# A change to a kernel

A Trainium2 kernel in raw Bass. Each change is traced through the code before it is run; then its result is given, and at the end why.

## The inputs

From the reference program:

~~~python
D_MODEL = 1024
BATCH = 1
SEQ = 1024
DEPTH = 2
D_MIX = D_MODEL
EPS = 1e-5
ATTN_HEADS = 4
ATTN_QK_DIM = 64
ATTN_V_DIM = 2 * ATTN_QK_DIM
ATTN_WIDTH = ATTN_HEADS * ATTN_V_DIM
Q_BLOCK = 128
ROPE_THETA = 500000.0
ROT_DIM = ATTN_QK_DIM // 4
SC_WIDTH = 256
SC_CONV = 3
SSD_HEADS = 4
SSD_HEAD_DIM = 64
SSD_WIDTH = SSD_HEADS * SSD_HEAD_DIM
SSD_GROUPS = 2
SSD_STATE = 128
SSD_HEADS_PER_GROUP = SSD_HEADS // SSD_GROUPS
SSD_CONV = 3
SSD_CHUNK = 128
SSD_XBC = SSD_WIDTH + 2 * SSD_GROUPS * SSD_STATE
D_FF = 2816
FFN_CONV = 3
Q_COLS = ATTN_HEADS * 2 * ATTN_QK_DIM
K_COLS = Q_COLS
V_COLS = ATTN_WIDTH
_SEG = [Q_COLS, K_COLS, V_COLS, SC_WIDTH, SC_WIDTH, SC_WIDTH, SSD_WIDTH, SSD_XBC, SSD_HEADS, SSD_HEADS]
SPLITS = [int(v) for v in np.cumsum(_SEG)[:-1]]
IN_COLS = int(sum(_SEG))
kernel_name = "hymba_style_bidir_diffattn_shortconv_ssd"
F32 = jnp.float32
~~~

The reference program's inputs, by name, type and shape:

~~~text
x: float32 [1, 1024, 1024]
positions: int32 [1, 1024]
norm_mix_g: float32 [2, 1024]
w_in: float32 [2, 1024, 3336]
lam_q1: float32 [2, 64]
lam_k1: float32 [2, 64]
lam_q2: float32 [2, 64]
lam_k2: float32 [2, 64]
subln_g: float32 [2, 128]
sc_conv_w: float32 [2, 3, 256]
ssd_conv_w: float32 [2, 3, 768]
ssd_conv_b: float32 [2, 768]
ssd_dt_bias: float32 [2, 2, 4]
ssd_a_log: float32 [2, 2, 4]
ssd_d: float32 [2, 4]
ssd_norm_g: float32 [2, 256]
w_out: float32 [2, 1024, 1024]
norm_ffn_g: float32 [2, 1024]
w_up: float32 [2, 1024, 5632]
ffn_conv_w: float32 [2, 3, 5632]
ffn_conv_b: float32 [2, 5632]
w_down: float32 [2, 2816, 1024]
final_norm_g: float32 [1024]
~~~

## The kernel

This version passes the check below. Parts that the changes do not touch are left out, as marked.

~~~python
import math
from contextlib import ExitStack
import numpy as np
import concourse.bass as bass
from concourse import mybir
F32 = mybir.dt.float32
F32R = mybir.dt.float32r
I32 = mybir.dt.int32
ALU = mybir.AluOpType
ACT = mybir.ActivationFunctionType
AX_X = mybir.AxisListType.X
P = 128
HALF = 512
EPS = 1e-5
ROPE_THETA = 500000.0
RING = 6
RAW = 3
# ... lines 18 to 21 left out
def build(nc, x, positions, norm_mix_g, w_in, lam_q1, lam_k1, lam_q2, lam_k2, subln_g, sc_conv_w,
          ssd_conv_w, ssd_conv_b, ssd_dt_bias, ssd_a_log, ssd_d, ssd_norm_g, w_out,
          norm_ffn_g, w_up, ffn_conv_w, ffn_conv_b, w_down, final_norm_g, out):
    _, S, D = x.shape
    L = w_in.shape[0]
    KT = D // P
    TB = S // P
    DQK = lam_q1.shape[1]
    DV = subln_g.shape[1]
    HEADS = 4
    ROT = DQK // 4
    R2 = ROT // 2
    HC = 2 * HEADS
    SCW = sc_conv_w.shape[2]
    SCT = SCW // P
    SSDW = ssd_norm_g.shape[1]
    XT = SSDW // P
    XBCT = ssd_conv_w.shape[2] // P
    NH = ssd_d.shape[1]
    FF = w_down.shape[1]
    FT = FF // P
    CH = 2
    NCH = FT // CH
    assert (S, D, DQK, DV, KT, TB, SCT, XT, XBCT, NH) == (1024, 1024, 64, 128, 8, 8, 2, 2, 6, 4)
    assert FT % CH == 0
    COL_Q, COL_K, COL_V, COL_SC = 0, HC * DQK, 2 * HC * DQK, 2 * HC * DQK + HEADS * DV
    COL_Z = COL_SC + 3 * SCW
    COL_XBC = COL_Z + SSDW
    COL_DT = COL_XBC + XBCT * P
# ... lines 51 to 56 stand in the diff
    DT_PANELS = (0, 1, 3, 4)
    F0_PANELS = (2, 5)
    P_F = 4
    P_G = P_F + 2 * len(F_TILES)
    P_OUT = P_G + KT * len(GROUPS)
    P_UP0 = P_OUT + 2 * KT
# ... lines 63 to 66 left out
    PANELS = P_DN + DNN
# ... lines 68 to 72 left out
    C_XW = C_G2 + KT
    C_XB = C_XW + 3 * XBCT
    C_SW = C_XB + XBCT
    C_NG = C_SW + 3 * SCT
    C_SUB = C_NG + XT
# ... lines 78 to 80 left out
    C_D = C_DTB + 2 * NH
# ... lines 82 to 84 left out
    LAM_INIT = [0.8 - 0.6 * math.exp(-0.3 * l) for l in range(L)]
    with ExitStack() as ctx:
        def sb(name, shape, dt=F32):
            return ctx.enter_context(nc.sbuf_tensor(name, shape, dt))
# ... lines 89 to 94 left out
        whi = [sb(f"whi{i}", [P, HALF], F32R) for i in range(RING)]
        wlo = [sb(f"wlo{i}", [P, HALF], F32R) for i in range(RING)]
        ident = sb("ident", [P, P])
        identr = sb("identr", [P, P], F32R)
        ones = sb("ones", [P, P])
        upto = sb("upto", [P, P])
        downto = sb("downto", [P, P])
        capf = sb("capf", [P, P])
        capb = sb("capb", [P, P])
        prm = sb("prm", [P, L, NPRM])
# ... lines 105 to 111 stand in the diff
        nmax = sb("nmax", [P, 2, 2])
        lsum = sb("lsum", [P, 2, 2])
# ... lines 114 to 119 stand in the diff
            def at(name, offset, shape, dt=F32):
                n = 4
# ... lines 122 to 126 left out
        h_at = region(base_h, 2 * KT * S * 4)
        a_at = region(base_a, 74 * KB)
        slab_a = sb("slab_a", [P, base_a - nc.sbuf_base + 74 * KB], mybir.dt.uint8)
        ahi = h_at("ahi", 0, [P, KT, S], F32R)
# ... lines 131 to 137 stand in the diff
        yc = a_at("yc", 48 * KB, [P, SCT, S])
# ... lines 139 to 148 stand in the diff
        seg = a_at("seg", 40 * KB, [P, 2, NH, P])
        erow = a_at("erow", 44 * KB, [P, 2, NH, P])
        xb_tok = [a_at(f"xb_tok{i}", (64 + 2 * i) * KB, [P, 4 * P]) for i in range(2)]
# ... lines 152 to 158 stand in the diff
        sqs = a_at("sqs", 40 * KB, [P, XT, S])
        acc = a_at("acc", 64 * KB, [P, S])
# ... lines 161 to 179 left out
        ps = ctx.enter_context(nc.psum_tensor("ps", [P, 8, HALF], F32))
        def pair(u):
            k = u % 4
            return ps[:, 2 * k:2 * k + 2, :].rearrange("p b n -> p (b n)")
        def pair(k):
            return ps[:, 2 * k:2 * k + 2, :].rearrange("p b n -> p (b n)")
        def half(k, h):
            return ps[:, 2 * k + h, :]
        class Count:
            def __init__(self, name, n, credit=0):
                self.sem, self.n, self.credit = ctx.enter_context(nc.semaphore(name)), n, credit
            def until(self, l, k):
                return l * self.n + k + self.credit
        s_raw = [sem(f"raw_loaded{i}") for i in range(RAW)]
        s_split = Count("panels_split", PANELS, RAW)
        s_hi = Count("panels_hi", PANELS)
        s_panel = Count("panels_used", PANELS, RING)
# ... lines 197 to 199 left out
        s_const = sem("constants_made")
# ... lines 201 to 263 left out
        s_g = Count("group_bank_ready", (TB - 1) * len(GROUPS))
        s_ge = Count("group_rows_stored", TB * len(GROUPS))
# ... lines 266 to 268 left out
        s_kl = Count("k_lo_ready", TB)
        s_kt = Count("k_transposed", TB)
        s_ks = Count("k_stack_ready", TB)
        ITS = HEADS * TB
        s_qh = Count("q_hi_split", ITS)
        s_ql = Count("q_lo_split", ITS)
        s_qt = Count("q_transposed", ITS, 2)
        s_qs = Count("q_stack_ready", ITS, 1)
        s_s = Count("scores_ready", 2 * ITS, 4)
        s_mx = Count("maxima_ready", 2 * ITS)
        s_e = Count("exps_ready", 2 * ITS, 2)
        s_rl = Count("sum_reciprocals_ready", ITS)
        s_cc = Count("mix_factor_ready", ITS)
        s_w = Count("weights_mixed", ITS, 2)
        s_wt = Count("weights_transposed", ITS, 2)
        s_we = Count("weights_key_major", ITS, 1)
# ... lines 285 to 293 stand in the diff
        s_res = Count("residual_added", KT)
        s_mr = Count("mlp_tile_scaled", 2 * FT)
# ... lines 296 to 300 left out
        s_mh = Count("mlp_hi_ready", FT)
        s_ml = Count("mlp_lo_ready", FT)
# ... lines 303 to 311 stand in the diff
                    period(hd, j + LAST)
            for j in range(TB):
                period(HEADS - 1, j + LAST)
        def exists(hd, j):
            return not isinstance(hd, int) or 0 <= hd * TB + j < ITS
        def hi_of(act, l, p, i=None, width=HALF):
            at = p if i is None else p + i * STEP
            loads = p // RAW + 1 if i is None else p // RAW + 1 + i * (STEP // RAW)
            act.wait_ge(s_raw[p % RAW], (l * (PANELS // RAW) + loads) * 16)
            act.wait_ge(s_panel.sem, s_panel.until(l, at - RING + 1))
            nc.scalar.activation(whi[p % RING][:, 0:width], raw[p % RAW][:, 0:width], ACT.Copy).then_inc(s_hi.sem, 1)
# ... lines 323 to 347 left out
        def _(sp):
# ... lines 349 to 375 left out
            w_out_t = w_out.rearrange("l (k p) n -> l p k n", p=P)
            w_up_t = w_up.rearrange("l (k p) n -> l p k n", p=P)
            def load(l, dst, src, p, i=None, also=False):
                sp.wait_ge(s_split.sem, s_split.until(l, (p if i is None else p + i * STEP) - RAW + 1 + also))
                sp.dma_start(dst, src).then_inc(s_raw[p % RAW], 16)
            def one(ap, l):
                return ap[bass.ds(l, 1)].rearrange("l p k n -> (l p) k n")
            def dt_slot(p):
                return raw[p % RAW][:, 0:16].rearrange("p (k n) -> p k n", n=8)
            def tiles_slot(p):
                return raw[p % RAW][:, :].rearrange("p (k c) -> p k c", c=P)
# ... lines 387 to 389 left out
            def load_dn(l, q, p, chunk, i=None):
                src = w_down[bass.ds(l, 1), bass.ds(chunk * (CH * P) + (q % CH) * P, P),
                             (q // CH) * HALF:(q // CH + 1) * HALF].rearrange("l p n -> (l p) n")
                load(l, raw[p % RAW][:, :], src, p, i)
            with nc.sync.Fori(0, L) as l:
# ... lines 395 to 407 left out
                for n, (_, col) in enumerate(GROUPS):
                    for k in range(KT):
                        p = P_G + KT * n + k
                        dst = raw[p % RAW][:, :].rearrange("p (k n) -> p k n", k=1)
                        src = one(w_in_t[:, :, k:k + 1, col:col + HALF], l)
                        if col == k == 0:
                            sp.dma_start(dst, src).then_inc(s_raw[p % RAW], 16)
                            continue
                        load(l, dst, src, p, also=GROUPS[(n + 1) % len(GROUPS)][1] == 0 and k == KT - 1)
# ... lines 417 to 423 stand in the diff
                    for q in range(UPN):
                        load_up(l, q, P_BODY + q, i + 1, i)
# ... lines 426 to 429 left out
            for p in range(LOOKAHEAD):
                sp.wait_ge(s_split.sem, s_split.until(L, p - RAW + 1))
                src = (w_in_t[0, :, 0:2, COL_DT:COL_DT + 8] if p in DT_PANELS else
                       w_in_t[0, :, 0:4, COL_XBC:COL_XBC + P])
                sp.dma_start((dt_slot if p in DT_PANELS else tiles_slot)(p), src).then_inc(s_raw[p % RAW], 16)
            sp.dma_start(fg_row[:, :], final_norm_g.partition_broadcast(P)).then_inc(s_fg, 16)
            for b in range(TB):
                sp.wait_ge(s_row, b + 1)
                sp.dma_start(out[0, b * P:(b + 1) * P, :], o_row[b % 2][:, :]).then_inc(s_out[b % 2], 16)
            for i in range(2):
                sp.wait_ge(s_out[i], 16 * (TB // 2))
        N_SETUP = 16 * (L * (4 + 7 + 4 + 2 + NH) + 1)
        @block.gpsimd
        def _(pool):
            g = nc.gpsimd
            g.memset(ident[:, :], 0.0).then_inc(s_const, 1)
            g.memset(ones[:, :], 1.0).then_inc(s_const, 1)
# ... lines 447 to 453 stand in the diff
                                         (capf, capf, -1e30, 1), (capb, capb, -1e30, -1)):
                g.affine_select(out=dst[:, :], in_=src[:, :], compare_op=ALU.is_ge, fill=fill, base=0,
                                pattern=[[sign, P]], channel_multiplier=-sign).then_inc(s_const, 1)
            def power(c_in, c_out, l, k, n, dst=None):
                pool.wait_ge(c_in.sem, c_in.until(l, k))
                g.tensor_tensor((rstd if dst is None else dst)[:, 0:n], small[:, 0:n], minus_half[:, 0:n],
                                ALU.pow).then_inc(c_out.sem, 1)
            def rotary(l, n, rows, b):
                v = rows[:, b, :].rearrange("p (h d) -> p h d", d=DQK)
                t1, t2 = v[:, :, 0:R2], v[:, :, R2:ROT]
                c = cosT[:, b:b + 1, :].broadcast_to([P, HC, R2])
                s = sinT[:, b:b + 1, :].broadcast_to([P, HC, R2])
                if n or b:
                    pool.wait_ge(s_rb.sem, s_rb.until(l, TB * n + b))
                pool.wait_ge(s_ge.sem, s_ge.until(l, TB * (n + 1) + b + 1))
                g.tensor_tensor(rot[:, 0, :, :], t1, c, ALU.mult)
                g.tensor_tensor(rot[:, 1, :, :], t2, s, ALU.mult)
                g.tensor_tensor(rot[:, 2, :, :], t2, c, ALU.mult)
                g.tensor_tensor(rot[:, 3, :, :], t1, s, ALU.mult).then_inc(s_ra.sem, 1)
                pool.wait_ge(s_ra.sem, s_ra.until(l, TB * n + b + 1))
                g.tensor_tensor(t1, rot[:, 0, :, :], rot[:, 1, :, :], ALU.subtract)
                g.tensor_tensor(t2, rot[:, 2, :, :], rot[:, 3, :, :], ALU.add).then_inc(s_rb.sem, 1)
            pool.wait_ge(s_aset, 3)
            with nc.gpsimd.Fori(0, L) as l:
                power(s_ms, s_rs, l, 1, TB, rs)
                for t in range(SCT):
# ... lines 480 to 482 left out
                    g.tensor_tensor(yc[:, t, :], yc[:, t, :], row, ALU.mult).then_inc(s_ss.sem, 1)
                    pool.wait_ge(s_ss.sem, s_ss.until(l, 3 * t + 1))
                    g.tensor_tensor(yc[:, t, :], yc[:, t, :], row, ALU.mult).then_inc(s_ss.sem, 1)
# ... lines 486 to 504 stand in the diff
        def _(act):
            a = nc.scalar
# ... lines 507 to 510 left out
            def operand_hi(k, gain):
                a.activation(ahi[:, k, :], xT[:, k, :], ACT.Copy, scale=gain).then_inc(s_hh.sem, 1)
            def store_rs_row(l, n, k):
                act.wait_ge(s_nb.sem, s_nb.until(l, n + 1))
                a.activation(rs_row[:, :], pair(k), ACT.Copy).then_inc(s_nr.sem, 1)
            def col(c):
                return pc[:, c:c + 1]
# ... lines 518 to 523 left out
            for l in range(L):
                a_log = prm[:, l, C_A:C_A + 2 * NH]
                last = a.activation(a_log, a_log, ACT.Exp)
# ... lines 527 to 539 left out
            with nc.scalar.Fori(0, L) as l:
# ... lines 541 to 596 left out
                for c in range(TB):
# ... lines 598 to 608 left out
                    for n in slot_tiles(c):
                        kind, t, _ = F_TILES[n]
                        if kind == "c":
                            act.wait_ge(s_panel.sem, s_panel.until(l, P_F + 2 * n + 2))
                            act.wait_ge(s_nr2.sem, s_nr2.until(l, 1))
                            a.activation(yc[:, t, :], pair(f_pair(n)), ACT.Copy).then_inc(s_sa.sem, 1)
                for n, (kind, _) in enumerate(GROUPS):
                    for k in range(KT):
                        ahead(hi_of, act, l, P_G + KT * n + k)
# ... lines 618 to 634 stand in the diff
                        act.wait_ge(s_rb.sem, s_rb.until(l, TB + b + 1))
                        if b >= 2:
                            act.wait_ge(s_kt.sem, s_kt.until(l, b - 1))
                        a.activation(ksp[b % 2][:, :, 0, :], k_tok[:, b, :].rearrange("p (h d) -> p h d", d=DQK),
# ... lines 639 to 650 stand in the diff
                    act.wait_ge(s_rl.sem, s_rl.until(l, it + 1))
                    r0 = rlsum[:, j % 4, 0:1]
                    a.activation(o_tok[:, j % TB, bass.ds(hd * DV + j // TB * DV, DV)], ps[:, 7, 0:DV], ACT.Copy,
                                 scale=r0).then_inc(s_oe.sem, 1)
                    a.activation(osq[:, :], ps[:, 7, 0:DV], ACT.Square, scale=r0,
                                 accum_out=ssq[:, bass.ds(it, 1)]).then_inc(s_os.sem, 1)
                def exps(hd, j):
                    it = hd * TB + j
                    act.wait_ge(s_w.sem, s_w.until(l, it - 1))
                    for c in range(2):
                        act.wait_ge(s_mx.sem, s_mx.until(l, 2 * it + c + 1))
                        a.activation(E[:, j % 2, c, :], pair(c), ACT.Exp, bias=nmax[:, j % 2, c:c + 1],
                                     accum_out=lsum[:, j % 2, c:c + 1]).then_inc(s_e.sem, 1)
                def store_weights(hd, j):
                    it = hd * TB + j
                    act.wait_ge(s_wt.sem, s_wt.until(l, it + 1))
# ... lines 667 to 672 stand in the diff
                    if exists(hd, p - 3):
                        head_output(hd, p - 3)
                    if exists(hd, p + 1):
# ... lines 676 to 691 stand in the diff
                    if n < KT - 1:
                        act.wait_ge(s_res.sem, s_res.until(l, n + 1))
                        square_tile(l, KT + n)
                act.wait_ge(s_panel.sem, s_panel.until(l, P_UP0))
                for k in range(KT):
# ... lines 697 to 699 left out
                    operand_hi(k, col(C_G2 + k))
# ... lines 701 to 749 left out
        def _(dve):
            v = nc.vector
            links = [0]
            def link(ins, value=None):
                links[0] += 1
                ins.then_inc(s_dlink, 1)
                dve.wait_ge(s_dlink, links[0])
            def col(c):
                return pc[:, c:c + 1]
            def add_squares(l, k):
                src = (sq, sq2)[k % 2]
# ... lines 761 to 770 left out
            def diagonals(l, n, c_rs, c_dg, dst, count, factor=rstd):
                dve.wait_ge(c_rs.sem, c_rs.until(l, n + 1))
                for b in range(count):
                    last = v.tensor_scalar(dst(b), ident[:, :], factor[:, b:b + 1], None, ALU.mult)
# ... lines 775 to 780 left out
            def operand_lo(l, k, gain):
                dve.wait_ge(s_hh.sem, s_hh.until(l, k + 1))
                n = k % KT
                v.scalar_tensor_tensor(out=alo[:, n, :], in0=xT[:, n, :], scalar=gain, in1=ahi[:, n, :].bitcast(F32),
                                       op0=ALU.mult, op1=ALU.subtract).then_inc(s_hl.sem, 1)
            def scale_tile(k, c_out):
                v.tensor_tensor(pair(k), pair(k), rs_row[:, :], ALU.mult).then_inc(c_out.sem, 1)
            def taps(l, dst, src, w0, w2, c_mid, c_end, k):
                v.scalar_tensor_tensor(out=dst[:, 1:S], in0=src[:, 0:S - 1], scalar=w0, in1=dst[:, 1:S],
                                       op0=ALU.mult, op1=ALU.add).then_inc(c_mid.sem, 1)
                dve.wait_ge(c_mid.sem, c_mid.until(l, k))
                v.scalar_tensor_tensor(out=dst[:, 0:S - 1], in0=src[:, 1:S], scalar=w2, in1=dst[:, 0:S - 1],
                                       op0=ALU.mult, op1=ALU.add).then_inc(c_end.sem, 1)
# ... lines 794 to 800 stand in the diff
            v.tensor_tensor(lamp[:, :, :, :], lamv[:, 0:4:2, :, :], lamv[:, 1:4:2, :, :], ALU.mult).then_inc(s_dlink, 1)
            links[0] += 1
            dve.wait_ge(s_dlink, links[0])
            v.tensor_reduce(lams[:, :, :], lamp[:, :, :, :], AX_X, ALU.add).then_inc(s_dset, 1)
            dve.wait_ge(s_pset, 2 * 3 + 1)
            for l in range(L):
                at = 0
                for i, n in enumerate((4 * FT, 4 * FT, C_LAM - C_G1)):
# ... lines 809 to 815 stand in the diff
            for l in range(L):
                a_row = prm[:, l, C_A:C_A + 2 * NH]
                link(v.tensor_scalar(a_row, a_row, -1.0, None, ALU.mult))
            dve.wait_ge(s_aset, 2)
            for l in range(L):
                m = prm[:, l, C_LAM:C_LAM + 1]
                link(v.tensor_tensor(m, lams[:, 1, l:l + 1], lams[:, 0, l:l + 1], ALU.subtract))
                link(v.tensor_scalar(m, m, -LAM_INIT[l], None, ALU.add))
# ... lines 824 to 840 left out
            with nc.vector.Fori(0, L) as l:
# ... lines 842 to 967 left out
                for c in range(TB):
# ... lines 969 to 978 left out
                    for g in range(XT):
                        cT = xbc[:, 4 + g:5 + g, c * P:(c + 1) * P].unsqueeze(1).broadcast_to([P, 2, 2, P])
                        e4 = erow[:, :, 2 * g:2 * g + 2, :]
                        last = v.tensor_tensor(e4, e4, cT, ALU.mult)
# ... lines 983 to 988 left out
                    for h in range(NH):
                        last = v.tensor_scalar(seg[:, 0, h, :], seg[:, 0, h, :], DT[:, c, h:h + 1], None, ALU.mult)
                    last.then_inc(s_mf.sem, 1)
                    dve.wait_ge(s_mf.sem, s_mf.until(l, c + 1))
                    for h in range(NH):
                        last = v.scalar_tensor_tensor(out=seg[:, 0, h, :], in0=seg[:, 1, h, :],
# ... lines 995 to 999 left out
                    for g in range(XT):
                        gram = ps[:, 2, g * P:(g + 1) * P].unsqueeze(1).broadcast_to([P, 2, P])
                        m = seg[:, 0, 2 * g:2 * g + 2, :]
                        last = v.tensor_tensor(m, gram, m, ALU.mult)
# ... lines 1004 to 1009 left out
                for p in range(P_G, P_OUT):
                    ahead(lo_of, dve, l, p)
                    if p == P_G + KT:
                        dve.wait_ge(s_ysum.sem, s_ysum.until(l, 1))
                        v.tensor_scalar(small[:, 0:XT * TB], ps[:, 7, 0:XT * TB], 1.0 / P, EPS, ALU.mult,
                                        ALU.add).then_inc(s_yms.sem, 1)
                        diagonals(l, 0, s_yrs, s_ydg, lambda b: sqs[:, b // TB, (b % TB) * P:(b % TB + 1) * P], XT * TB)
                    if p == P_G + 2 * KT:
                        for g in range(XT):
# ... lines 1019 to 1025 stand in the diff
                                    ALU.subtract).then_inc(s_kl.sem, 1)
                def q_hi(hd, j):
                    it = hd * TB + j
                    dve.wait_ge(s_qt.sem, s_qt.until(l, it - 1))
# ... lines 1030 to 1035 stand in the diff
                        v.tensor_reduce(nmax[:, j % 2, c:c + 1], pair(c), AX_X, ALU.max,
                                        negate=True).then_inc(s_mx.sem, 1)
                def mix_weights(hd, j):
                    it = hd * TB + j
                    dve.wait_ge(s_e.sem, s_e.until(l, 2 * it + 2))
                    dve.wait_ge(s_os.sem, s_os.until(l, it - 3))
                    v.reciprocal(rlsum[:, j % 4, :], lsum[:, j % 2, :]).then_inc(s_rl.sem, 1)
                    dve.wait_ge(s_rl.sem, s_rl.until(l, it + 1))
                    v.scalar_tensor_tensor(out=mix[:, j % 2:j % 2 + 1], in0=lsum[:, j % 2, 0:1],
                                           scalar=rlsum[:, j % 4, 1:2], in1=col(C_LAM), op0=ALU.mult,
                                           op1=ALU.mult).then_inc(s_cc.sem, 1)
                    dve.wait_ge(s_cc.sem, s_cc.until(l, it + 1))
                    dve.wait_ge(s_wt.sem, s_wt.until(l, it - 1))
# ... lines 1049 to 1054 stand in the diff
                    if exists(hd, p + 1):
# ... lines 1056 to 1079 stand in the diff
                    dve.wait_ge(s_panel.sem, s_panel.until(l, P_OUT + 2 * n + 2))
                    v.tensor_tensor(xT[:, n, :], pair(n % 4), xT[:, n, :], ALU.add).then_inc(s_res.sem, 1)
                    if n:
                        add_squares(l, KT + n - 1)
                for k in range(KT):
                    if k == 2:
                        add_squares(l, 2 * KT - 1)
                    operand_lo(l, KT + k, col(C_G2 + k))
# ... lines 1088 to 1155 left out
        def _(pe):
            t = nc.tensor
            def k_tile(outs, w_hi, w_lo, xhi, xlo, first, last):
                for h in range(2):
                    t.matmul(outs[h], w_hi, xhi[:, h * HALF:(h + 1) * HALF], start=first, stop=False)
                for h in range(2):
                    t.matmul(outs[h], w_hi, xlo[:, h * HALF:(h + 1) * HALF], start=False, stop=False)
                for h in range(2):
                    mm = t.matmul(outs[h], w_lo, xhi[:, h * HALF:(h + 1) * HALF], start=False, stop=last)
                return mm
            def halves(k, rows=P):
                return [ps[0:rows, 2 * k + h, :] for h in range(2)]
# ... lines 1168 to 1178 left out
            def feature_tile(l, p, k, i=None, ready=None, between=()):
                for kt in range(KT):
                    if ready is not None:
                        pe.wait_ge(ready[0].sem, ready[0].until(l, ready[1] + kt + 1))
                    for at, work in between:
                        if at == kt:
                            work()
                    k_tile_of(l, p, k, kt, i)
# ... lines 1187 to 1192 left out
            def rs_broadcast(l, n):
                pe.wait_ge(s_dg.sem, s_dg.until(l, n + 1))
                for b in range(TB):
                    mm = t.matmul(pair((3, 1)[n])[:, b * P:(b + 1) * P], ones[:, :], sq[:, b * P:(b + 1) * P],
                                  start=True, stop=True)
                mm.then_inc(s_nb.sem, 1)
            pe.sem_inc(s_panel.sem, s_panel.credit)
            pe.sem_inc(s_qt.sem, s_qt.credit)
# ... lines 1201 to 1207 stand in the diff
                    t.transpose(ps[:, 3 * l + i, 0:n], stage[l][i][0:n, :], ident[0:n, 0:n]).then_inc(s_pset, 1)
            pe.wait_ge(s_dlink, 2)
            t.transpose(ps[:, 6, 0:TB], pos_f[:, :], ident[0:TB, 0:TB]).then_inc(s_pset, 1)
# ... lines 1211 to 1218 left out
            with nc.tensor.Fori(0, L) as l:
# ... lines 1220 to 1243 left out
                def mixed(first, last):
                    for u in range(first, last):
                        n, kt = MIXED + u // KT, u % KT
# ... lines 1247 to 1364 left out
                for n in range(len(GROUPS)):
                    for k in range(KT):
# ... lines 1367 to 1370 left out
                        for b in range(TB):
# ... lines 1372 to 1377 left out
                            if n and k == 0:
                                pe.wait_ge(s_ge.sem, s_ge.until(l, TB * (n - 1) + b + 1))
# ... lines 1380 to 1385 left out
                            xh, xl = ahi[:, k, b * P:(b + 1) * P], alo[:, k, b * P:(b + 1) * P]
                            w_h, w_l = whi[p % RING][:, :], wlo[p % RING][:, :]
                            t.matmul(ps[:, b, :], xh, w_h, start=k == 0, stop=False)
                            t.matmul(ps[:, b, :], xh, w_l, start=False, stop=False)
                            mm = t.matmul(ps[:, b, :], xl, w_h, start=False, stop=k == KT - 1)
# ... lines 1391 to 1410 stand in the diff
                        mm = t.transpose(ps[:, 6, n * P:(n + 1) * P].bitcast(F32R),
# ... lines 1412 to 1419 stand in the diff
                        for part in range(2):
                            for h in range(2):
                                mm = t.matmul(half(c, h), qT[j % 2][:, c, part, :],
                                              kst[:, bass.ds(hd * 2 + (j // TB * 2 + c), 1), h * HALF:(h + 1) * HALF]
                                              .rearrange("p a n -> p (a n)"), start=part == 0, stop=part == 1)
                        mm.then_inc(s_s.sem, 1)
                def turn_weights(hd, j):
                    it = hd * TB + j
                    pe.wait_ge(s_w.sem, s_w.until(l, it + 1))
                    pe.wait_ge(s_we.sem, s_we.until(l, it))
# ... lines 1430 to 1432 left out
                def weigh_v(hd, j):
                    it = hd * TB + j
# ... lines 1435 to 1441 left out
                def pe_period(hd, p):
                    if exists(hd, p + 1):
                        scores(hd, p + 1)
                    if exists(hd, p - 1):
                        turn_weights(hd, p - 1)
                    if exists(hd, p - 2):
# ... lines 1448 to 1464 stand in the diff
                    for n in range(4):
                        m = 4 * h + n
# ... lines 1467 to 1523 left out
~~~

## The check

Each version is built for the chip and then run in the instruction-level simulator with its race detector on. The run must end, and the outputs must be finite and agree with the reference within bounds. A version can fail by a data race, a semaphore race, a deadlock, NaN or inf, wrong values, a read of memory that it has not written, or a refusal by the build. The simulator fills memory that was never written with NaN and refuses most reads of bytes that still belong to an earlier tile.

## Change 1, to the kernel above

~~~diff
--- before.py
+++ after.py
@@ -51,6 +51,7 @@
     F_TILES = ([("xbc", t, COL_XBC + t * P) for t in range(XBCT)] + [("z", t, COL_Z + t * P) for t in range(XT)]
                + [(kind, t, COL_SC + n * SCW + t * P) for t in range(SCT) for kind, n in (("c", 1), ("h", 2), ("b", 0))])
     GROUPS = [("v", COL_V), ("q", COL_Q), ("k", COL_K)]
+    OUT_ORDER = (6, 7, 4, 5, 0, 1, 2, 3)
     MIXED = XBCT + XT
     SLOTS = [10, 6, 6, 6, 5, 5, 5, 5]
     assert len(SLOTS) == TB and sum(SLOTS) == (len(F_TILES) - MIXED) * KT
@@ -105,7 +106,7 @@
         pc = sb("pc", [P, NPRM])
         cosT = sb("cosT", [P, TB, R2])
         sinT = sb("sinT", [P, TB, R2])
-        small = sb("small", [P, 64])
+        small = sb("small", [P, 32])
         minus_half = sb("minus_half", [P, 32])
         rstd = sb("rstd", [P, 32])
         rs = sb("rs", [P, 2 * TB])
@@ -114,6 +115,8 @@
         rlsum = sb("rlsum", [P, 4, 2])
         mix = sb("mix", [P, 2])
         ssq = sb("ssq", [P, HEADS * TB])
+        eps_dv = sb("eps_dv", [P, 1])
+        srs = sb("srs", [P, 2])
         base_a = (nc.sbuf_base + 63) // 64 * 64
         KB = 1024
         def region(base, limit):
@@ -131,7 +134,8 @@
         alo = h_at("alo", 32 * KB, [P, KT, S], F32R)
         kst = h_at("kst", 32 * KB, [P, HC, S], F32R)
         E = h_at("E", 0, [P, 2, 2, S])
-        WT = [h_at(f"WT{i}", (20 + 4 * i) * KB, [P, TB, P]) for i in range(2)]
+        qsp = [h_at(f"qsp{i}", (16 + 2 * i) * KB, [P, 2, 2, 2, DQK], F32R) for i in range(2)]
+        qT = [h_at(f"qT{i}", (20 + 2 * i) * KB, [P, 2, 2, P], F32R) for i in range(2)]
         q_tok = a_at("q_tok", 0, [P, TB, HEADS * DV])
         v_tok = a_at("v_tok", 16 * KB, [P, TB, HEADS * DV])
         o_tok = q_tok
@@ -139,10 +143,8 @@
         ys = a_at("ys", 56 * KB, [P, XT, S])
         ksp = [a_at(f"ksp{i}", (64 + 4 * i) * KB, [P, HC, 2, DQK], F32R) for i in range(2)]
         k_tok = a_at("k_tok", 32 * KB, [P, TB, HC * DQK])
-        qsp = [a_at(f"qsp{i}", (32 + 2 * i) * KB, [P, 2, 2, 2, DQK], F32R) for i in range(2)]
-        qT = [a_at(f"qT{i}", (36 + 2 * i) * KB, [P, 2, 2, P], F32R) for i in range(2)]
         W = [a_at(f"W{i}", (40 + 4 * i) * KB, [P, S]) for i in range(2)]
-        yn = h_at("yn", 0, [P, HEADS, TB, P])
+        WT = [a_at(f"WT{i}", (64 + 4 * i) * KB, [P, TB, P]) for i in range(2)]
         xbc = a_at("xbc", 0, [P, XBCT, S])
         st = a_at("st", 24 * KB, [P, TB, XT, 2, P])
         cv = [a_at(f"cv{i}", (40 + 4 * i) * KB, [P, S]) for i in range(2)]
@@ -152,7 +154,7 @@
         xw = [a_at(f"xw{i}", (68 + 2 * i) * KB, [P, 2, NH, DQK]) for i in range(2)]
         dtT = a_at("dtT", 24 * KB, [8, S])
         rot = a_at("rot", 72 * KB, [P, 4, HC, R2])
-        osq = a_at("osq", 64 * KB, [P, P])
+        osq = a_at("osq", 72 * KB, [P, P])
         DW = TB * 2 * NH
         dtb_ = [a_at(f"dt{i}", 72 * KB + i * 4 * DW, [P, TB, 2 * NH]) for i in range(8)]
         DT_EXP, DT, DT_W, DT_DEC, DT_A, DT_CUM = (dtb_[i] for i in (2, 7, 0, 1, 4, 5))
@@ -285,9 +287,9 @@
         s_o = Count("head_product_ready", ITS, 2)
         s_oe = Count("head_output_stored", ITS, 1)
         s_os = Count("head_squares_summed", ITS, 4)
-        s_oms = Count("head_mean_squares_ready", 1)
-        s_ors = Count("head_rstd_ready", 1)
-        s_on = Count("heads_normed", HEADS)
+        s_hms = Count("head_block_eps_added", ITS)
+        s_hrs = Count("head_block_rstd_ready", ITS)
+        s_hn = Count("head_block_normed", ITS)
         s_ot = Count("heads_transposed", HEADS)
         s_yh = Count("outputs_hi_ready", KT)
         s_yl = Count("outputs_lo_ready", KT)
@@ -303,9 +305,10 @@
         s_dr = Count("down_tile_ready", NCH * (KT - 2))
         s_dn = Count("down_tile_added", NCH * KT, KT)
         STEP = UPN + DNN
+        EARLY = 3
         FIRST, LAST = -4, 3
         def pipeline(engine, period):
-            for p in range(FIRST, LAST):
+            for p in range(FIRST + EARLY, LAST):
                 period(0, p)
             with engine.Fori(0, HEADS - 1) as hd:
                 for j in range(TB):
@@ -417,7 +420,7 @@
                 for n in range(KT):
                     for h in range(2):
                         p = P_OUT + 2 * n + h
-                        load(l, tiles_slot(p), one(w_out_t[:, :, 4 * h:4 * h + 4, n * P:(n + 1) * P], l), p)
+                        load(l, tiles_slot(p), one(w_out_t[:, :, 4 - 4 * h:8 - 4 * h, n * P:(n + 1) * P], l), p)
                 for q in range(UPN):
                     load_up(l, q, P_UP0 + q, 0)
                 with nc.sync.Fori(0, NCH - 1) as i:
@@ -447,7 +450,8 @@
             g.memset(capf[:, :], 0.0).then_inc(s_const, 1)
             g.memset(capb[:, :], 0.0).then_inc(s_const, 1)
             g.memset(minus_half[:, :], -0.5).then_inc(s_const, 1)
-            pool.wait_ge(s_const, 5)
+            g.memset(eps_dv[:, :], EPS * DV).then_inc(s_const, 1)
+            pool.wait_ge(s_const, 6)
             g.affine_select(out=ident[:, :], in_=ident[:, :], compare_op=ALU.not_equal, fill=1.0, base=0,
                             pattern=[[-1, P]], channel_multiplier=1).then_inc(s_const, 1)
             for dst, src, fill, sign in ((upto, ones, 0.0, 1), (downto, ones, 0.0, -1),
@@ -486,19 +490,32 @@
                     pool.wait_ge(s_sc.sem, s_sc.until(l, 5 * t + 4))
                     g.tensor_tensor(yc[:, t, :], yc[:, t, :], row, ALU.mult).then_inc(s_ss.sem, 1)
                 power(s_yms, s_yrs, l, 1, XT * TB)
-                for n, rows in enumerate((q_tok, k_tok)):
-                    for b in range(TB):
-                        rotary(l, n, rows, b)
                 def q_lo(hd, j):
                     src = q_tok[:, j % TB, bass.ds(hd * DV + j // TB * DV, DV)].rearrange("p (c d) -> p c d", d=DQK)
                     pool.wait_ge(s_qh.sem, s_qh.until(l, hd * TB + j + 1))
                     g.tensor_tensor(qsp[j % 2][:, :, 1, :, :], src.unsqueeze(2).broadcast_to([P, 2, 2, DQK]),
                                     qsp[j % 2][:, :, 0, :, :].bitcast(F32), ALU.subtract).then_inc(s_ql.sem, 1)
+                def head_norm(hd, j):
+                    it = hd * TB + j
+                    o = o_tok[:, j % TB, bass.ds(hd * DV + j // TB * DV, DV)]
+                    pool.wait_ge(s_os.sem, s_os.until(l, it + 1))
+                    g.tensor_tensor(srs[:, 0:1], ssq[:, bass.ds(it, 1)], eps_dv[:, :], ALU.add).then_inc(s_hms.sem, 1)
+                    pool.wait_ge(s_hms.sem, s_hms.until(l, it + 1))
+                    g.tensor_tensor(srs[:, 1:2], srs[:, 0:1], minus_half[:, 0:1], ALU.pow).then_inc(s_hrs.sem, 1)
+                    pool.wait_ge(s_hrs.sem, s_hrs.until(l, it + 1))
+                    g.tensor_tensor(o, o, srs[:, 1:2].broadcast_to([P, DV]), ALU.mult).then_inc(s_hn.sem, 1)
+                for b in range(TB):
+                    rotary(l, 0, q_tok, b)
+                for b in range(TB):
+                    rotary(l, 1, k_tok, b)
+                    if b in (3, 5, 7):
+                        q_lo(0, b // 2 - 1)
                 def pool_period(hd, p):
                     if exists(hd, p + 4):
                         q_lo(hd, p + 4)
+                    if exists(hd, p - 3):
+                        head_norm(hd, p - 3)
                 pipeline(nc.gpsimd, pool_period)
-                power(s_oms, s_ors, l, 1, ITS)
                 power(s_ms, s_rs, l, 2, TB, rs)
             power(s_ms, s_rs, L, 1, TB, rs)
         @block.scalar
@@ -618,17 +635,23 @@
                         if n == k == 0:
                             act.wait_ge(s_yz.sem, s_yz.until(l, TB))
                             a.activation(sqs[:, :, :], ys[:, :, :], ACT.Square).then_inc(s_ysq.sem, 1)
-                    for b in range(TB):
+                    for b in range(TB if kind != "k" else 0):
                         if b < TB - 1:
                             act.wait_ge(s_g.sem, s_g.until(l, (TB - 1) * n + b + 1))
                         else:
                             act.wait_ge(s_panel.sem, s_panel.until(l, P_G + KT * (n + 1)))
-                        dst = {"v": v_tok, "q": q_tok, "k": k_tok}[kind]
+                        dst = {"v": v_tok, "q": q_tok}[kind]
                         r = rs[:, TB + b:TB + b + 1] if kind == "q" else rs[:, b:b + 1]
                         a.activation(dst[:, b, :], ps[:, b, :], ACT.Copy, scale=r).then_inc(s_ge.sem, 1)
+                def q_stack(hd, j):
+                    it = hd * TB + j
+                    act.wait_ge(s_qt.sem, s_qt.until(l, it + 1))
+                    act.wait_ge(s_s.sem, s_s.until(l, 2 * it - 2))
+                    a.activation(qT[j % 2][:, :, :, :].rearrange("p c s q -> p (c s q)"), ps[:, 6, :],
+                                 ACT.Copy).then_inc(s_qs.sem, 1)
                 def store_stack(b):
                     act.wait_ge(s_kt.sem, s_kt.until(l, b + 1))
-                    a.activation(kst[:, :, b * P:(b + 1) * P], pair(b % 4).rearrange("p (h n) -> p h n", n=P),
+                    a.activation(kst[:, :, b * P:(b + 1) * P], pair(b % 3).rearrange("p (h n) -> p h n", n=P),
                                  ACT.Copy).then_inc(s_ks.sem, 1)
                 for b in range(TB + 1):
                     if b < TB:
@@ -639,12 +662,8 @@
                                      ACT.Copy).then_inc(s_kh.sem, 1)
                     if b:
                         store_stack(b - 1)
-                def q_stack(hd, j):
-                    it = hd * TB + j
-                    act.wait_ge(s_qt.sem, s_qt.until(l, it + 1))
-                    act.wait_ge(s_s.sem, s_s.until(l, 2 * it - 2))
-                    a.activation(qT[j % 2][:, :, :, :].rearrange("p c s q -> p (c s q)"), ps[:, 6, :],
-                                 ACT.Copy).then_inc(s_qs.sem, 1)
+                    if b == 6:
+                        q_stack(0, 0)
                 def head_output(hd, j):
                     it = hd * TB + j
                     act.wait_ge(s_o.sem, s_o.until(l, it + 1))
@@ -667,6 +686,13 @@
                     act.wait_ge(s_o.sem, s_o.until(l, it - 1))
                     a.activation(WT[j % 2][:, :, :].rearrange("p b q -> p (b q)"), pair(2),
                                  ACT.Copy).then_inc(s_we.sem, 1)
+                y_parts = (yc[:, 0, :], yc[:, 1, :], ys[:, 0, :], ys[:, 1, :])
+                def part_hi(kt):
+                    a.activation(ahi[:, kt, :], y_parts[kt - HEADS], ACT.Copy).then_inc(s_yh.sem, 1)
+                def head_hi(h):
+                    act.wait_ge(s_ot.sem, s_ot.until(l, h + 1))
+                    act.wait_ge(s_w.sem, s_w.until(l, ITS - 1 + h // 2))
+                    a.activation(ahi[:, h, :], pair(h), ACT.Identity, bias=0.0, scale=col(C_SUB)).then_inc(s_yh.sem, 1)
                 def act_period(hd, p):
                     if exists(hd, p + 2):
                         q_stack(hd, p + 2)
@@ -676,16 +702,23 @@
                         exps(hd, p + 1)
                     if exists(hd, p - 1):
                         store_weights(hd, p - 1)
+                    left = ITS + 3 - (hd * TB + p) if isinstance(hd, int) else None
+                    if left == 6:
+                        part_hi(6)
+                    if left == 5:
+                        part_hi(7)
+                    if left == 4:
+                        act.wait_ge(s_s.sem, s_s.until(l, 2 * ITS))
+                        part_hi(4)
+                        part_hi(5)
+                    if left == 3:
+                        head_hi(0)
+                    if left == 2:
+                        head_hi(1)
+                        head_hi(2)
+                    if left == 1:
+                        head_hi(3)
                 pipeline(nc.scalar, act_period)
-                for t, src in enumerate((yc[:, 0, :], yc[:, 1, :], ys[:, 0, :], ys[:, 1, :])):
-                    if t == 0:
-                        act.wait_ge(s_on.sem, s_on.until(l, 1))
-                    a.activation(ahi[:, HEADS + t, :], src, ACT.Copy).then_inc(s_yh.sem, 1)
-                for h in range(HEADS):
-                    act.wait_ge(s_ot.sem, s_ot.until(l, h + 1))
-                    if h == 0:
-                        act.wait_ge(s_ot.sem, s_ot.until(l, HEADS))
-                    a.activation(ahi[:, h, :], pair(h), ACT.Identity, bias=0.0, scale=col(C_SUB)).then_inc(s_yh.sem, 1)
                 for n in range(KT):
                     ahead(hi_of, act, l, P_OUT + 2 * n)
                     ahead(hi_of, act, l, P_OUT + 2 * n + 1)
@@ -794,7 +827,7 @@
             dve.sem_inc(s_split.sem, s_split.credit)
             dve.sem_inc(s_w.sem, s_w.credit)
             dve.sem_inc(s_dn.sem, s_dn.credit)
-            dve.wait_ge(s_const, 10)
+            dve.wait_ge(s_const, 11)
             link(v.tensor_copy(identr[:, :], ident[:, :]))
             dve.wait_ge(s_setup, N_SETUP)
             link(v.tensor_copy(pos_f[:, :], pos_i[:, :]))
@@ -809,7 +842,7 @@
                     link(v.tensor_copy(prm[:, l, at:at + n], ps[:, 3 * l + i, 0:n]))
                     at += n
                 sub = prm[:, l, C_SUB:C_SUB + 1]
-                link(v.tensor_scalar(sub, sub, 1.0 - LAM_INIT[l], None, ALU.mult))
+                link(v.tensor_scalar(sub, sub, (1.0 - LAM_INIT[l]) * DV ** 0.5, None, ALU.mult))
             for l in range(L):
                 link(v.tensor_copy(prm[:, l, C_GN:C_GN + KT], prm[:, (l + 1) % L, C_G1:C_G1 + KT]))
             dve.wait_ge(s_aset, 1)
@@ -1019,7 +1052,13 @@
                             dve.wait_ge(s_ynb.sem, s_ynb.until(l, g + 1))
                             v.scalar_tensor_tensor(out=ys[:, g, :], in0=ys[:, g, :], scalar=col(C_NG + g),
                                                    in1=pair(2 + g), op0=ALU.mult, op1=ALU.mult).then_inc(s_yn.sem, 1)
-                for b in range(TB):
+                def store_k(b):
+                    if b < TB - 1:
+                        dve.wait_ge(s_g.sem, s_g.until(l, (TB - 1) * 2 + b + 1))
+                    else:
+                        dve.wait_ge(s_panel.sem, s_panel.until(l, P_OUT))
+                    v.tensor_scalar(k_tok[:, b, :], ps[:, b, :], rs[:, b:b + 1], None, ALU.mult).then_inc(s_ge.sem, 1)
+                def k_lo(b):
                     dve.wait_ge(s_kh.sem, s_kh.until(l, b + 1))
                     rows = k_tok[:, b, :].rearrange("p (h d) -> p h d", d=DQK)
                     v.tensor_tensor(ksp[b % 2][:, :, 1, :], rows, ksp[b % 2][:, :, 0, :].bitcast(F32),
@@ -1030,6 +1069,16 @@
                     src = q_tok[:, j % TB, bass.ds(hd * DV + j // TB * DV, DV)].rearrange("p (c d) -> p c d", d=DQK)
                     v.tensor_copy(qsp[j % 2][:, :, 0, :, :], src.unsqueeze(2).broadcast_to([P, 2, 2, DQK])
                                   ).then_inc(s_qh.sem, 1)
+                for b in range(3):
+                    store_k(b)
+                for b in range(3, TB):
+                    store_k(b)
+                    k_lo(b - 3)
+                q_hi(0, 0)
+                q_hi(0, 1)
+                for b in range(TB - 3, TB):
+                    k_lo(b)
+                q_hi(0, 2)
                 def maxima(hd, j):
                     for c in range(2):
                         dve.wait_ge(s_s.sem, s_s.until(l, 2 * (hd * TB + j) + c + 1))
@@ -1049,6 +1098,17 @@
                     v.scalar_tensor_tensor(out=W[j % 2][:, :], in0=E[:, j % 2, 1, :],
                                            scalar=mix[:, j % 2:j % 2 + 1], in1=E[:, j % 2, 0, :],
                                            op0=ALU.mult, op1=ALU.add).then_inc(s_w.sem, 1)
+                y_parts = (yc[:, 0, :], yc[:, 1, :], ys[:, 0, :], ys[:, 1, :])
+                def part_lo(n):
+                    kt = OUT_ORDER[n]
+                    dve.wait_ge(s_yh.sem, s_yh.until(l, n + 1))
+                    v.tensor_tensor(alo[:, kt, :], y_parts[kt - HEADS], ahi[:, kt, :].bitcast(F32),
+                                    ALU.subtract).then_inc(s_yl.sem, 1)
+                def head_lo(h):
+                    dve.wait_ge(s_yh.sem, s_yh.until(l, HEADS + h + 1))
+                    v.scalar_tensor_tensor(out=alo[:, h, :], in0=pair(h), scalar=col(C_SUB),
+                                           in1=ahi[:, h, :].bitcast(F32), op0=ALU.mult,
+                                           op1=ALU.subtract).then_inc(s_yl.sem, 1)
                 def dve_period(hd, p):
                     if exists(hd, p + 4):
                         q_hi(hd, p + 4)
@@ -1056,24 +1116,20 @@
                         maxima(hd, p + 1)
                     if exists(hd, p):
                         mix_weights(hd, p)
+                    left = ITS + 3 - (hd * TB + p) if isinstance(hd, int) else None
+                    if left == 4:
+                        part_lo(0)
+                        part_lo(1)
+                        part_lo(2)
+                        part_lo(3)
+                    if left == 3:
+                        head_lo(0)
+                    if left == 2:
+                        head_lo(1)
+                        head_lo(2)
+                    if left == 1:
+                        head_lo(3)
                 pipeline(nc.vector, dve_period)
-                dve.wait_ge(s_os.sem, s_os.until(l, ITS))
-                v.tensor_scalar(small[:, 0:ITS], ssq[:, :], 1.0 / DV, EPS, ALU.mult, ALU.add).then_inc(s_oms.sem, 1)
-                dve.wait_ge(s_ors.sem, s_ors.until(l, 1))
-                for h in range(HEADS):
-                    for b in range(TB):
-                        last = v.tensor_scalar(yn[:, h, b, :], o_tok[:, b, h * DV:(h + 1) * DV],
-                                               rstd[:, h * TB + b:h * TB + b + 1], None, ALU.mult)
-                    last.then_inc(s_on.sem, 1)
-                for t, src in enumerate((yc[:, 0, :], yc[:, 1, :], ys[:, 0, :], ys[:, 1, :])):
-                    dve.wait_ge(s_yh.sem, s_yh.until(l, t + 1))
-                    v.tensor_tensor(alo[:, HEADS + t, :], src, ahi[:, HEADS + t, :].bitcast(F32),
-                                    ALU.subtract).then_inc(s_yl.sem, 1)
-                for h in range(HEADS):
-                    dve.wait_ge(s_yh.sem, s_yh.until(l, HEADS + h + 1))
-                    v.scalar_tensor_tensor(out=alo[:, h, :], in0=pair(h), scalar=col(C_SUB),
-                                           in1=ahi[:, h, :].bitcast(F32), op0=ALU.mult,
-                                           op1=ALU.subtract).then_inc(s_yl.sem, 1)
                 for n in range(KT):
                     ahead(lo_of, dve, l, P_OUT + 2 * n)
                     ahead(lo_of, dve, l, P_OUT + 2 * n + 1)
@@ -1201,7 +1257,7 @@
             pe.sem_inc(s_s.sem, s_s.credit)
             pe.sem_inc(s_wt.sem, s_wt.credit)
             pe.sem_inc(s_o.sem, s_o.credit)
-            pe.wait_ge(s_const, 10)
+            pe.wait_ge(s_const, 11)
             pe.wait_ge(s_setup, N_SETUP)
             for l in range(L):
                 for i, n in enumerate((4 * FT, 4 * FT, C_LAM - C_G1)):
@@ -1391,20 +1447,10 @@
                             if k == KT - 1 and b < TB - 1:
                                 mm.then_inc(s_g.sem, 1)
                         mm.then_inc(s_panel.sem, 1)
-                for b in range(TB):
-                    pe.wait_ge(s_kl.sem, s_kl.until(l, b + 1))
-                    if b < 4:
-                        pe.wait_ge(s_ge.sem, s_ge.until(l, TB * 2 + 2 * b + 2))
-                    else:
-                        pe.wait_ge(s_ks.sem, s_ks.until(l, b - 3))
-                    for h in range(HC):
-                        mm = t.transpose(pair(b % 4)[:, h * P:(h + 1) * P].bitcast(F32R),
-                                         ksp[b % 2][:, h, :, :].rearrange("p a d -> p (a d)"), identr[:, :])
-                    mm.then_inc(s_kt.sem, 1)
                 def q_turn(hd, j):
                     it = hd * TB + j
                     if isinstance(hd, int) and it == 0:
-                        pe.wait_ge(s_ks.sem, s_ks.until(l, TB))
+                        pe.wait_ge(s_ge.sem, s_ge.until(l, TB * 2 + 7))
                     pe.wait_ge(s_ql.sem, s_ql.until(l, it + 1))
                     pe.wait_ge(s_qs.sem, s_qs.until(l, it))
                     for n in range(4):
@@ -1412,8 +1458,23 @@
                                          qsp[j % 2][:, n // 2, n % 2, :, :].rearrange("p a d -> p (a d)"),
                                          identr[:, :])
                     mm.then_inc(s_qt.sem, 1)
+                for b in range(TB):
+                    pe.wait_ge(s_kl.sem, s_kl.until(l, b + 1))
+                    if b < 3:
+                        pe.wait_ge(s_ge.sem, s_ge.until(l, TB * 2 + 2 * b + 2))
+                    else:
+                        pe.wait_ge(s_ks.sem, s_ks.until(l, b - 2))
+                    for h in range(HC):
+                        mm = t.transpose(pair(b % 3)[:, h * P:(h + 1) * P].bitcast(F32R),
+                                         ksp[b % 2][:, h, :, :].rearrange("p a d -> p (a d)"), identr[:, :])
+                    mm.then_inc(s_kt.sem, 1)
+                    if b == 4:
+                        q_turn(0, 0)
+                q_turn(0, 1)
                 def scores(hd, j):
                     it = hd * TB + j
+                    if isinstance(hd, int) and it == 0:
+                        pe.wait_ge(s_ks.sem, s_ks.until(l, TB))
                     pe.wait_ge(s_qs.sem, s_qs.until(l, it + 1))
                     for c in range(2):
                         pe.wait_ge(s_e.sem, s_e.until(l, 2 * it - 1 + c))
@@ -1448,17 +1509,39 @@
                         weigh_v(hd, p - 2)
                     if exists(hd, p + 3):
                         q_turn(hd, p + 3)
-                pipeline(nc.tensor, pe_period)
-                for h in range(HEADS):
-                    pe.wait_ge(s_on.sem, s_on.until(l, h + 1))
+                def turn_head(h):
+                    pe.wait_ge(s_hn.sem, s_hn.until(l, (h + 1) * TB))
+                    if h < 2:
+                        pe.wait_ge(s_e.sem, s_e.until(l, 2 * ITS - 1 + h))
+                    else:
+                        pe.wait_ge(s_we.sem, s_we.until(l, ITS))
                     for b in range(TB):
-                        mm = t.transpose(pair(h)[:, b * P:(b + 1) * P], yn[:, h, b, :], ident[:, :])
+                        mm = t.transpose(pair(h)[:, b * P:(b + 1) * P], o_tok[:, b, h * DV:(h + 1) * DV], ident[:, :])
                     mm.then_inc(s_ot.sem, 1)
-                pe.wait_ge(s_yl.sem, s_yl.until(l, KT))
+                def tail_period(hd, p):
+                    pe_period(hd, p)
+                    left = ITS + 3 - (hd * TB + p) if isinstance(hd, int) else None
+                    if left in (4, 3, 2):
+                        turn_head(4 - left)
+                pipeline(nc.tensor, tail_period)
                 for n in range(KT):
+                    if n == 0:
+                        pe.wait_ge(s_yl.sem, s_yl.until(l, HEADS + 1))
                     if n >= 4:
                         pe.wait_ge(s_res.sem, s_res.until(l, n - 3))
-                    feature_tile(l, P_OUT + 2 * n, n % 4)
+                    for m, kt in enumerate(OUT_ORDER):
+                        p = P_OUT + 2 * n + m // 4
+                        if m % 4 == 0:
+                            pe.wait_ge(s_split.sem, s_split.until(l, p + 1))
+                        if n == 0 and m == 4:
+                            turn_head(3)
+                        if n == 0:
+                            pe.wait_ge(s_yl.sem, s_yl.until(l, m + 1))
+                        j = kt % 4
+                        mm = k_tile(halves(n % 4), whi[p % RING][:, j * P:(j + 1) * P], wlo[p % RING][:, j * P:(j + 1) * P],
+                                    ahi[:, kt, :], alo[:, kt, :], m == 0, m == KT - 1)
+                        if m % 4 == 3:
+                            mm.then_inc(s_panel.sem, 1)
                 def down_half(chunk, h, p, i=None):
                     for q in range(CH):
                         pe.wait_ge(s_split.sem, s_split.until(l, p + q + 1 if i is None else p + q + 1 + i * STEP))
~~~

### Trace

Step 1. The hunks in the diff's order.
- `OUT_ORDER` added; `small` goes from 64 to 32 columns; `eps_dv` [P,1] and `srs` [P,2] are new.
- `qsp` and `qT` move from region a (32 to 40 KB) to region h (16 to 24 KB). `WT` moves from h to a at 64 KB, `osq` to a at 72 KB, and `yn` goes.
- Semaphores `s_oms`, `s_ors`, `s_on` go; `s_hms`, `s_hrs`, `s_hn` come, ITS increments each.
- `pipeline` starts at FIRST + EARLY = -1 instead of -4.
- SP swaps the two halves of each `w_out` panel pair.
- Pool: one more memset, rotary split in two loops with `q_lo(0, 0..2)` placed among the k rotations, and `head_norm` per block.
- ACT: the k rows leave ACT; `store_stack` uses `pair(b % 3)`; `q_stack(0, 0)` comes at b == 6; `part_hi` and `head_hi` run in the tail.
- DVE: setup scale includes DV ** 0.5; `store_k`, `k_lo`, `q_hi(0, 0..2)` before the pipeline; `part_lo` and `head_lo` in the tail.
- PE: k transposes over three bank pairs, `q_turn(0,0)` after b == 4, `q_turn(0,1)` after the loop, `turn_head` in the tail, output projection in `OUT_ORDER`.

Step 2. Constants. Pool memsets are ident, ones, capf, capb, minus_half, eps_dv: 6, matching `pool.wait_ge(s_const, 6)`. One select on ident plus four in the loop gives 11, matching the waits on DVE and PE. `eps_dv` has its writer before any use.

Step 3. `small` at 32 columns: the printed uses are `small[:, 0:XT * TB]` (16) and `power` with n = 8 or 16. All fit. The old `0:ITS` use is gone with its wait.

Step 4. Who counts `s_ge` now? ACT gives 16 (v, q), DVE gives 17 to 24 through `store_k`. Could a DVE increment come before ACT's sixteenth? PE in group n = 2, k = 0 waits `s_ge.until(l, TB * (n - 1) + b + 1)`, 16 at b = 7. `store_k(0)` waits `s_g` at 14 + 1, which PE raises only in that group's k = 7. The increments are ordered by that line.

Step 5. Banks of the k transposes. b = 0 writes banks 0 and 1 after `s_ge` 18 (`store_k(0)`, `store_k(1)`); b = 1 banks 2 and 3 after 20; b = 2 banks 4 and 5 after 22. b = 3 returns to banks 0 and 1 after `s_ks` 1, `store_stack(0)`; b = 7 uses pair(1) after `s_ks` 5, `store_stack(4)`, and 4 % 3 = 1. `q_turn(0,0)` writes bank 6 after `s_ge` 23, `store_k(6)`. The bank reuse is covered.

Step 6. Region h. `qsp` at 16 to 20 KB lies on `ahi[:, 4, :]`, `qT` on `ahi[:, 5, :]`. The first `qsp` write is `q_hi(0, 0)`, issued on DVE behind `store_k(7)`, which waits `s_panel.until(l, P_OUT)`. By then every group matmul reading `ahi` has finished. That overlap is safe.

Step 7. Does the new interleaving before the pipeline make progress? Take l = 0 and trace each queue; a wait blocks what stands behind it on that engine.

Pool: `rotary(l, 0, q_tok, b)` for b = 0 to 7 makes 8 increments of `s_rb`. Then the k loop: `rotary(l, 1, k_tok, b)` for b = 0, 1, 2, 3 makes 9 to 12. At b = 3, `if b in (3, 5, 7): q_lo(0, b // 2 - 1)` calls `q_lo(0, 0)`, since 3 // 2 - 1 = 0. Its first line is `pool.wait_ge(s_qh.sem, s_qh.until(l, hd * TB + j + 1))`, thus `s_qh` >= 1. `s_qh` is `Count("q_hi_split", ITS)`, with credit 0, so no starting increment meets the wait. `rotary(l, 1, k_tok, 4)` stands behind it.

DVE: `store_k(0..2)`, then `for b in range(3, TB)`: store_k(3), k_lo(0); store_k(4), k_lo(1); store_k(5), k_lo(2); store_k(6), k_lo(3); store_k(7), k_lo(4). Only then `q_hi(0, 0)`, which makes the first `s_qh` increment.

`k_lo(4)` starts with `dve.wait_ge(s_kh.sem, s_kh.until(l, b + 1))`: the fifth increment of `s_kh`.

ACT: the fifth `s_kh` increment comes from the `ksp` activation at b = 4, behind `act.wait_ge(s_rb.sem, s_rb.until(l, TB + b + 1))`: the thirteenth `s_rb` increment. Pool makes that at the end of `rotary(l, 1, k_tok, 4)`.

Step 8. Is the loop really closed? Pool `q_lo(0,0)` waits for DVE `q_hi(0,0)`; that stands behind DVE `k_lo(4)`; that waits for ACT's b = 4 `ksp` copy; that waits for Pool `rotary(1, 4)`; that stands behind Pool `q_lo(0,0)`.

The definitions of `s_rb` and `s_kh` are in left-out lines. Could a credit break the cycle? `until` adds the credit to every target, so a target k still means the k-th body increment provided the credit is given once at the start, as the other counters do. Pool's own `s_rb.until(l, TB * n + b)` between rotations reads the same numbering: before the rotation n = 1, b = 4 it expects 12. So 13 is the rotation that never issues.

Could ACT run its b = 4 copy another way? Its iterations are in order, and the `s_rb` wait has no condition besides b < TB. Could DVE reach `q_hi(0, 0)` earlier? Its only call before the pipeline's `q_hi(hd, p + 4)` is that line, and with p from -1 the pipeline starts at j = 3. No other path raises `s_qh`.

Step 9. What stands before the block? ACT at b = 3 completes with `s_rb` 12 and `s_kt` 2. DVE passes `k_lo(3)` and stops in `k_lo(4)` with `s_kh` at 4. PE does transposes b = 0 to 3 and stops at `s_kl` 5. Every engine then waits, SP eventually on `s_split`. This holds whatever the timings are.

Step 10. The remaining places, briefly. Fewer prologue periods skip p = -4 to -2: q_hi 0 to 2, q_lo 0 to 2, q_turn 0 and 1, q_stack 0. All are given explicitly, so the counts agree. The dropped EPS mean is replaced by sum + EPS * DV with gain DV ** 0.5, which is the same value algebraically. `w_out` rows 4 to 7 load first, matching `OUT_ORDER`. `eps_dv`, `srs` and `o_tok` are SBUF, so Pool may use them; the Trainium skill's GPSIMD page bars it only from PSUM. `WT` at a 64 KB overlays `ksp`; its first write follows all k transposes through `scores`' `s_ks` wait at TB.

Step 11. Weighing. The cycle of steps 7 and 8 is met in the first layer on every schedule, before the attention pipeline and the tail are reached. Nothing before it, in the lines printed, shows a race or an illegal operand. The forecast is a deadlock among Pool, DVE and ACT.

Verdict before the run: it deadlocks (chance of passing: 3 in 100).

### Result

The version deadlocked.

~~~text
DeadlockException: Deadlock detected!
simulate(): machine quiescent with 7 timeline(s) still parked — deadlock:
  Core 0: DVE waits for ACT, ACT waits for PL, PL waits for DVE.
  The program has branches, so an instruction said to be still to come may never run.
  Core 0: DVE is stuck at I-4703 (TensorTensor, kernel.py:1064): k_hi_ready (Sem176) is 4 and must be >= 5. ACT I-2417 (Activation, kernel.py:661) adds 1 on each pass of its loop, and ACT is stuck in that loop at I-2441; 7 more instructions would add to it.
  Core 0: ACT is stuck at I-2441 (EventSemaphore, just before kernel.py:661): rotary_written (Sem175) is 12 and must be >= 13. PL I-1134 (TensorTensor, kernel.py:479) adds 1 on each pass of its loop, and PL is stuck in that loop at I-1283; 15 more instructions would add to it.
  Core 0: PL is stuck at I-1283 (TensorTensor, kernel.py:496): q_hi_split (Sem180) is 0 and must be >= 1. DVE I-4709 (TensorCopy, kernel.py:1070) would add 1, but comes 2 instructions after I-4703, where DVE is stuck; 15 more instructions would add to it.
  Core 0: SP is stuck at I-10693 (FusedRegOps, just before kernel.py:383): panels_split (Sem103) is 63 and must be >= 64. DVE I-3815 (TensorTensor, kernel.py:329) adds 1 on each pass of its loop, and DVE is stuck in that loop at I-4703; 95 more instructions would add to it.
  Core 0: PE is stuck at I-8082 (EventSemaphore, just before kernel.py:1468): k_lo_ready (Sem177) is 4 and must be >= 5. DVE I-4685 (TensorTensor, kernel.py:1064) adds 1 on each pass of its loop, and DVE is stuck in that loop at I-4703; 7 more instructions would ad
~~~

## Trying a fix

Steps 7 and 8 found this cycle: the message's q_hi_split 0, k_hi_ready 4 and rotary_written 12 are its three ends. `q_lo(0, 0)` must stand behind Pool's k rotation 4; later calls at b = 5, 6, 7 keep all three ahead of the pipeline.

~~~diff
--- before.py
+++ after.py
@@ -509,6 +509,6 @@
                 for b in range(TB):
                     rotary(l, 1, k_tok, b)
-                    if b in (3, 5, 7):
-                        q_lo(0, b // 2 - 1)
+                    if b >= 5:
+                        q_lo(0, b - 5)
                 def pool_period(hd, p):
                     if exists(hd, p + 4):
~~~

Rotation 4 now precedes `q_lo(0, 0)`, so `k_lo(4)` and both first `q_hi` calls can finish. `q_hi(0, 2)` needs rotation 7 and `q_turn(0, 0)`; the former precedes `q_lo(0, 2)` and the latter needs only `q_lo(0, 0)`. The three increments of `s_ql` remain. The main risk is a fault in the tail that the deadlock hid, likely around left-out lines. Chance of passing: 85 in 100.

The patched version passed the check.

The run confirms that the change completes the check with `q_lo` at b = 5, 6, 7; the patched version was not run on a chip. The patch cures the fault, placing the first two splits later among the rotations. "must stand" is too strong: `q_hi(0, 0)` ahead of `k_lo(4)` would also break the cycle. "needs only" is false: `q_turn(0, 0)` also waits for `s_ge` 23 and stands behind transpose 4.

## Why change 1 failed

The deciding rule comes from the code and the message: a wait holds back everything behind it on its engine. Before the change, `q_lo(0, 0)` came in Pool's pipeline, after every rotation of its layer, so it held none of them back. A chip would hang too (not run): the Trainium skill's page on debugging hangs lists unsatisfiable semaphore waits as a cause.

The trace in hindsight. The forecast was right. Steps 7 and 8 decided it, and step 9 rightly placed where PE stops. Step 9's `s_kt` 2 is too small for ACT to complete b = 3: that pass also runs `store_stack(2)`, which waits for `s_kt` 3. Transpose 2 supplies that count, so the forecast is not touched. Step 8 had to assume the numbering of `s_rb` and `s_kh`, whose definitions are left out; the printed values settle that doubt. Step 10's checks on the tail were not reached by the failing run; the patched version ran through the tail and passed.

To carry over. When a wait, or the instruction that raises it, is moved among other work on an in-order engine, follow the wait to the instruction that raises it. Check that neither that instruction nor anything queued ahead of it needs, directly or through other engines, work queued behind the wait.
